# A change to a kernel

A Trainium2 kernel in Tile. Each change is traced through the code before it is run; then its result is given, and at the end why.

## The inputs

From the reference program:

~~~python
D_MODEL = 1024
BATCH = 1
SEQ = 256
DEPTH = 2
BLOCK = 128
HEAD_DIM = 64
N_HEADS_FOX = 16
N_HEADS_DIL = 16
WIDTH_FOX = N_HEADS_FOX * HEAD_DIM
WIDTH_DIL = N_HEADS_DIL * HEAD_DIM
DIL_PATTERNS = ((128, 1), (512, 4), (2048, 16))
N_HEADS_RET = 4
RET_QK_DIM = 256
RET_V_DIM = 512
RET_CHUNK = 128
ROT_BASE = 10000.0
EPS = 1e-6
NEG = -1e30
N_EVEN = (DEPTH + 1) // 2
N_ODD = DEPTH // 2
EVEN_IN = 4 * WIDTH_FOX + N_HEADS_FOX + 4 * WIDTH_DIL
EVEN_MIX = WIDTH_FOX + WIDTH_DIL
ODD_IN = 2 * N_HEADS_RET * RET_QK_DIM + 2 * N_HEADS_RET * RET_V_DIM
ODD_MIX = N_HEADS_RET * RET_V_DIM
f32 = jnp.float32
N_HEADS = 8
N_KV = 2
HPG = N_HEADS // N_KV
ATTN_W = N_HEADS * HEAD_DIM
KV_W = N_KV * HEAD_DIM
CONV_CH = D_MODEL - ATTN_W
CONV_W = 3
D_MIX = ATTN_W + CONV_CH
CMP_BLOCK = 32
CMP_STRIDE = 16
CMP_HIDDEN = 256
SEL_BLOCK = 64
SEL_TOPN = 16
WINDOW = 512
WIN_QBLOCK = 128
SEL_QCHUNK = 64
D_FF = 2816
N_EXPERTS = 8
TOP_K = 2
D_FF_EXPERT = 1408
N_DENSE = (DEPTH + 1) // 2
def setup_inputs(seed=0):
    out = dict(first_inputs(seed))
    for name, value in second_inputs(seed + 1).items():
        if name != "x":
            out[name + "_2"] = value
    return out
def setup_inputs(seed=0):
    import zlib
    import numpy as np
    out = dict(_drawn_inputs(seed))
    spreads = {}
    factors = {'even_norm': 4.29, 'cmp_pos_2': 4.638, 'cmp_b1_2': 8.0, 'cmp_b2_2': 8.0, 'odd_norm': 8.0}
    for name, (base, spread) in spreads.items():
        noise = np.random.default_rng([zlib.crc32(name.encode()), seed]).standard_normal(out[name].shape)
        drawn = base * np.exp(spread * noise) if base else spread * noise
        out[name] = jnp.asarray(drawn.astype(out[name].dtype))
    for name, factor in factors.items():
        out[name] = (out[name] * factor).astype(out[name].dtype)
    return out
~~~

## The kernel

This version passes the check below. Parts that the changes do not touch are left out, as marked.

~~~python
# ... lines 1 to 5 stand in the diff
from concourse import mybir
F32 = mybir.dt.float32
F32R = mybir.dt.float32r
BF = mybir.dt.bfloat16
I32 = mybir.dt.int32
AF = mybir.ActivationFunctionType
ALU = mybir.AluOpType
AX = mybir.AxisListType.X
S, D = 256, 1024
NEG = -1e30
# ... lines 16 to 27 stand in the diff
            t = self.raw_p.tile([128, 2048], F32, name="w_raw")
            self.nc.sync.dma_start(t[:, :ap.shape[1]], ap)
            self.raw[self.loaded] = (t, ap.shape[1])
            self.loaded += 1
    def split(self, upto):
        while self.split_to < min(upto, len(self.src)):
            self.load(self.split_to + 1)
            t, w = self.raw.pop(self.split_to)
            hi = self.hi_p.tile([128, 2048], F32R, name="w_hi")
            lo = self.lo_p.tile([128, 2048], F32R, name="w_lo")
            n = 2048 // self.pieces
# ... lines 39 to 52 stand in the diff
class Side:
    def __init__(self):
        self.queue, self.active = [], []
        self.every, self.count, self.ticks, self.delay = 1, 0, 0, 1
    def add(self, gen):
        self.queue.append([gen, self.ticks + self.delay])
    def run(self, it):
        it[1] += 1
        it[2] = next(it[0], "end")
# ... lines 62 to 67 left out
    def pump(self):
        self.count += 1
        if self.count % self.every == 0:
            self.advance()
    def advance(self):
# ... lines 73 to 76 left out
        if self.queue and self.ticks > self.queue[0][1] and (not self.active or self.active[-1][1] >= 3):
            self.active.append([self.queue.pop(0)[0], 0, None])
# ... lines 79 to 81 left out
            self.pre()
            self.advance()
class Stack:
    def __init__(self, nc, tc, ctx, a, out, order, dbg=None):
        self.nc, self.tc, self.a, self.out, self.dbg = nc, tc, a, out, dbg or {}
        self.const = ctx.enter_context(tc.tile_pool(name="const", bufs=1))
        self.wpools = [ctx.enter_context(tc.tile_pool(name=n, bufs=b))
# ... lines 89 to 95 stand in the diff
        self.pend = []
    def bank(self, shape):
        return self.ps.tile(shape, F32, name="ps")
    def small(self, w, name, dt=F32):
        return self.sm.tile([128, w], dt, name=name)
    def spare(self):
        return self.wpools[0].tile([128, 2048], F32, name="w_raw")[:].rearrange("p (t d) -> p t d", t=2)
    def rows(self, *aps, queue=None):
        t = self.spare()
        for i, ap in enumerate(aps):
            (queue or self.nc.gpsimd).dma_start(t[:, i, :], bass.AP(tensor=ap.tensor, offset=ap.offset,
                                                                  ap=[[0, 128], [1, D]]))
        return [t[:, i, :] for i in range(len(aps))]
    def mm3(self, out, l, r, start, stop):
        t = self.nc.tensor
        t.matmul(out, l[0], r[0], start=start, stop=False, skip_group_check=True)
        t.matmul(out, l[0], r[1], start=False, stop=False, skip_group_check=True)
        t.matmul(out, l[1], r[0], start=False, stop=stop, skip_group_check=True)
    def evac(self):
        self.side.pre()
        for f in self.pend:
            f()
        self.pend = []
    def feature_unit(self, done, chunks=2):
        self.evac()
        w = [t[:, :1024 * chunks].rearrange("p (k c) -> p k c", k=8) for t in self.W.next()]
        ps = self.bank([128, 2, S])
        for c in range(chunks):
            for k in range(8):
                self.mm3(ps[:, c, :], [t[:, k, c * 128:(c + 1) * 128] for t in w],
# ... lines 126 to 167 stand in the diff
        x, y, t = self.small(1, "rs_x"), self.small(1, "rs_y"), self.small(1, "rs_t")
        v.tensor_scalar(x[:], var, 0.5 * mul, 0.5 * eps, op0=ALU.mult, op1=ALU.add)
        yi = y[:].bitcast(I32)
        v.tensor_single_scalar(yi, x[:].bitcast(I32), 1, op=ALU.logical_shift_right)
        v.tensor_scalar(yi, yi, -1, 0x5f3759df - (1 << 22) - (1 << 31), op0=ALU.mult, op1=ALU.add)
        for _ in range(3):
            v.scalar_tensor_tensor(t[:], y[:], y[:], x[:], op0=ALU.mult, op1=ALU.mult)
            v.scalar_tensor_tensor(y[:], t[:], 1.5, y[:], op0=ALU.subtract, op1=ALU.mult)
# ... lines 176 to 178 left out
    def add_to_x(self, tt, acc, factor):
        for n, d in enumerate(self.halves()):
            xs = self.x[:, tt, d]
            if factor == 1.0:
                self.nc.vector.tensor_add(xs, xs, acc[n][:])
            else:
                self.nc.vector.scalar_tensor_tensor(xs, xs, factor, acc[n][:], op0=ALU.mult, op1=ALU.add)
    def rms(self, tt, g, out):
        xs = self.x[:, tt, :]
        ss = self.small(1, "ss")
        self.nc.scalar.activation(out, xs, AF.Square, accum_out=ss[:])
# ... lines 190 to 196 stand in the diff
        st = self.sm.tile([128, 2, 6], F32, name="ln_st")
        for n, d in enumerate(self.halves()):
            if acc is not None:
                v.scalar_tensor_tensor(xs[:, d], xs[:, d], ALPHA, acc[n][:], op0=ALU.mult, op1=ALU.add)
            if rms is not None:
                v.tensor_mul(xs[:, d], xs[:, d], rms[0][:, d])
            v.bn_stats(st[:, n, :], xs[:, d])
        mv = self.small(2, "ln_mv")
        v.bn_aggr(mv[:], st[:])
        if rms is None:
            r = self.rsqrt(mv[:, 1:2], 1.0, 1e-5)
        else:
            v.scalar_tensor_tensor(mv[:, 1:2], rms[1], 1e-5, mv[:, 1:2], op0=ALU.mult, op1=ALU.add)
# ... lines 210 to 230 stand in the diff
    def scores(self, q, kz, extra):
        S1, S0 = self.bank([128, 2, 256]), self.bank([128, 2, 128])
        for i, (a, b) in enumerate(((0, 0), (0, 1), (1, 0))):
            self.nc.tensor.matmul(S1[:], q[a][:, 128:256], kz[b][:], start=i == 0, stop=False, skip_group_check=True)
        extra(S1, S0, 1)
        for i, (a, b) in enumerate(((0, 0), (0, 1), (1, 0))):
            self.nc.tensor.matmul(S0[:], q[a][:, 0:128], kz[b][:, :, 0:128], start=i == 0, stop=False,
# ... lines 238 to 244 left out
    def softmax(self, P, S1, S0, gate=None):
# ... lines 246 to 251 left out
        for p, src, o in ((P1, S1, 0), (P0, S0, 2)):
            for h in range(2):
                s.activation(p[:, h, :], src[:, h, :], AF.Exp, bias=mx[:, o + h:o + h + 1],
# ... lines 255 to 259 left out
        for h in range(2):
            v.tensor_scalar(P1[:, h, :], P1[:, h, :], rs[:, h:h + 1], None, op0=ALU.mult)
            s.activation(P0[:, h, :], P0[:, h, :], AF.Copy, scale=rs[:, 2 + h:3 + h])
        return P1, P0
    def transpose_p(self, P, P1, P0):
        T1, T0 = self.bank([128, 2, 2, 128]), self.bank([128, 2, 128])
# ... lines 266 to 280 left out
    def setup(self, dm):
        nc, a, c = self.nc, self.a, self.const
        self.x = c.tile([128, 2, D], F32, name="x")
        self.xs = self.spare()
        cst = c.tile([128, 328], F32, name="cst")
        g, = self.rows(a["even_norm"], queue=nc.scalar)
        for tt in range(2):
# ... lines 288 to 290 left out
        self.W.load(RAW - 2)
# ... lines 292 to 295 left out
        self.xT = [c.tile([128, 8, S], F32R, name=f"xT{i}") for i in range(2)]
        for tt in range(2):
            self.rms(tt, g, self.xs[:, tt, :])
        nc.vector.tensor_copy(self.identr[:], self.ident)
        nc.vector.tensor_copy(self.cm[:], cst[:, 128:256])
    def even(self):
        nc, a, tc = self.nc, self.a, self.tc
        with ExitStack() as ctx:
# ... lines 304 to 323 left out
            self.split_into(dm[0][:], dm[1][:], dmf[:])
            def fa_done(ps):
                z, ab, u, l = (self.xs[0:16, 0, S * i:S * i + S] for i in range(4))
                v = nc.vector
                v.tensor_scalar(z, ps[0:16, 0, :], bf[:], None, op0=ALU.add)
                v.scalar_tensor_tensor(ab, z, -1.0, z, op0=ALU.mult, op1=ALU.min)
                nc.scalar.activation(ab, ab, AF.Exp)
                v.tensor_scalar(u, ab, 1.0, None, op0=ALU.add)
                nc.scalar.activation(l, u, AF.Ln)
                v.tensor_scalar(u, u, -1.0, None, op0=ALU.add)
                v.tensor_sub(ab, ab, u)
                v.tensor_scalar(u, u, 1.0, None, op0=ALU.add)
# ... lines 336 to 338 left out
                v.scalar_tensor_tensor(l, z, 0.0, l, op0=ALU.min, op1=ALU.subtract)
                v.memset(u, 1.0)
                v.tensor_tensor_scan(z, u, l, 0.0, op0=ALU.mult, op1=ALU.subtract)
                self.split_into(cc[0][:], cc[1][:], z)
# ... lines 343 to 362 left out
            pairs, vs, gs = {}, {}, {}
            self.side.every = 2
            def qk_done(i, ps):
                q = [io.tile([128, S], F32R, name=f"q{j}") for j in range(2)]
                self.split_into(q[0][:], q[1][:], ps[:, 0, :], 0.125)
                kz = kzs[i % 2]
                for g in range(2):
                    r = slice(64 * g, 64 * g + 64)
                    self.split_into(kz[0][r, g, :], kz[1][r, g, :], ps[r, 1, :])
                pairs[i] = (q, kz)
            def v_done(i, ps):
                t = io.tile([128, 2, S], F32, name="v")
                nc.scalar.activation(t[:], ps[:], AF.Copy)
                vs[i] = t
            def g_done(i, ps):
                th = io.tile([128, 2, S], F32, name="th", bufs=1)
                nc.scalar.activation(th[:], ps[:], AF.Tanh, scale=0.5)
                t = io.tile([128, 2, S], F32, name="g")
                nc.vector.scalar_tensor_tensor(t[:], th[:], 1.0, ps[:], op0=ALU.add, op1=ALU.mult)
                gs[i] = t
            def attend(i, ch):
                q, kz = pairs.pop(i)
# ... lines 385 to 389 left out
                yield
                o = self.o.tile([128, S], F32, name="o")
                vt = vs[ch // 2][:].rearrange("p t (c h d) -> p t c h d", c=2, h=2)[:, :, ch % 2]
                self.pv(o, PT, vt[:, 0], vt[:, 1], True, True)
                yt = P.tile([128, S], F32, name="y", bufs=1)
                nc.vector.scalar_tensor_tensor(yt[:], o[:], 0.5, gs[ch // 2][:, ch % 2, :], op0=ALU.mult, op1=ALU.mult)
                self.split_into(y[0][:, ch, :], y[1][:, ch, :], yt[:])
# ... lines 397 to 403 stand in the diff
                    for e in range(2):
                        ch = 2 * b + e
                        self.feature_unit(lambda ps, ch=ch: (qk_done(ch, ps), self.side.add(attend(ch, ch))))
            g, = self.rows(a["odd_norm"])
            part = lambda c: [t[:, c, :] for t in y]
            acc = self.out_units(list(range(8, 16)), part)
            self.side.drain()
# ... lines 411 to 417 stand in the diff
        nc, a, tc, v = self.nc, self.a, self.tc, self.nc.vector
        with ExitStack() as ctx:
            self.sm = ctx.enter_context(tc.tile_pool(name="sm", bufs=4))
            big = ctx.enter_context(tc.tile_pool(name="l1", bufs=1))
            y = [big.tile([128, 16, S], F32R, name=f"y{i}") for i in range(2)]
            cs = big.tile([128, 2, S], F32, name="cs")
            nc.gpsimd.dma_start(cs[:], a["cossin"])
# ... lines 425 to 428 left out
            def rot_done(key, ps):
# ... lines 430 to 435 left out
                self.split_into(p[0][:], p[1][:], r[:])
                qk[key] = p
            def v_done(c, ps):
                if c == 0:
                    vs[0] = [io.tile([128, 2, 512], F32R, name=f"v{j}") for j in range(2)]
                d = slice(256 * c, 256 * c + 256)
                self.split_into(vs[0][0][:, :, d], vs[0][1][:, :, d], ps[:])
            def g_done(h, c, ps):
                if c == 0:
                    gs[h] = io.tile([128, 2, 512], F32, name="gs", bufs=2)
                th = io.tile([128, 2, S], F32, name="rt")
                nc.scalar.activation(th[:], ps[:], AF.Tanh, scale=0.5)
                v.scalar_tensor_tensor(gs[h][:, :, 256 * c:256 * c + 256], th[:], 1.0, ps[:], op0=ALU.add, op1=ALU.mult)
                if c == 1:
                    ready.add(h)
            def retain(h, q, k, vv):
                st = self.bank([128, 2, S])
                for sb in range(2):
                    for j in range(2):
                        l = [t[:, j, sb * 128:(sb + 1) * 128] for t in k]
                        self.mm3(st[:, sb, :], l, [t[:, j, :] for t in q], j == 0, j == 1)
# ... lines 457 to 462 left out
                self.split_into(Ap[0][:], Ap[1][:], A[:])
                yield
                o = [self.bank([128, 512]) for _ in range(2)]
                for tt, b, sb, first, last in ((0, 0, 0, True, True), (1, 1, 0, True, False), (1, 2, 1, False, True)):
                    self.mm3(o[tt][:], [t[:, b, :] for t in Ap], [t[:, sb, :] for t in vv], first, last)
                yield
                yn = io.tile([128, 2, 512], F32, name="yn")
                for tt in range(2):
# ... lines 471 to 474 left out
                    v.scalar_tensor_tensor(mr[:], mv[:, 0:1], -1.0, r[:], op0=ALU.mult, op1=ALU.mult)
                    nc.scalar.activation(yn[:, tt, :], o[tt][:], AF.Identity, bias=mr[:], scale=r[:])
                while h not in ready:
                    yield
                for tt in range(2):
                    v.scalar_tensor_tensor(yn[:, tt, :], yn[:, tt, :], 0.5, gs[h][:, tt, :], op0=ALU.mult, op1=ALU.mult)
                    ps = self.bank([128, 4, 128])
                    for c in range(4):
                        nc.tensor.transpose(ps[:, c, :], yn[:, tt, c * 128:(c + 1) * 128], self.ident)
                    d = slice(tt * 128, (tt + 1) * 128)
# ... lines 485 to 503 stand in the diff
                ms = self.small(1, "ms")
# ... lines 505 to 512 stand in the diff
        with ExitStack() as ctx:
            self.sm = ctx.enter_context(tc.tile_pool(name="sm", bufs=4))
            big = ctx.enter_context(tc.tile_pool(name="mx", bufs=1))
            cv = ctx.enter_context(tc.tile_pool(name="conv", bufs=1))
            P = ctx.enter_context(tc.tile_pool(name="mxp", bufs=2))
            two = lambda n, sh, dt=F32R, pool=None: [(pool or big).tile(sh, dt, name=f"{n}{j}") for j in range(2)]
            yc, q = two("yc", [128, 4, S]), two("q", [128, 4, S])
# ... lines 520 to 531 left out
            def q_done(j, ps):
                self.split_into(q[0][:, 2 * j:2 * j + 2, :], q[1][:, 2 * j:2 * j + 2, :], ps[:], 0.125)
            def k_done(ps):
                for i, n in enumerate(("s", "w")):
                    for g in range(2):
                        r = slice(64 * g, 64 * g + 64)
                        self.split_into(kz[n][0][r, g, :], kz[n][1][r, g, :], ps[r, i, :])
            def v_done(ps):
                s.activation(vv[:], ps[:], AF.Copy)
            def gates_done(ps):
                th = cv.tile([32, S], F32, name="t")
                s.activation(th[:], ps[0:32, 0, :], AF.Tanh, scale=0.5)
                pt = self.bank([128, 2, 32])
                for tt in range(2):
                    nc.tensor.transpose(pt[:, tt, :], th[:, tt * 128:(tt + 1) * 128], self.ident[0:32, 0:32])
                v.tensor_scalar(gt[:], pt[:], 0.5, 0.5, op0=ALU.mult, op1=ALU.add)
# ... lines 548 to 571 left out
            def bg_done(j, ps):
                for i in range(2):
# ... lines 574 to 576 left out
                    v.tensor_scalar(t[:], z[:, 2:S + 2], wc[:, c, 2:3], None, op0=ALU.mult)
                    v.scalar_tensor_tensor(t[:], z[:, 1:S + 1], wc[:, c, 1:2], t[:], op0=ALU.mult, op1=ALU.add)
                    v.scalar_tensor_tensor(t[:], z[:, 0:S], wc[:, c, 0:1], t[:], op0=ALU.mult, op1=ALU.add)
                    v.tensor_mul(t[:], t[:], ps[:, i, :])
                    self.split_into(yc[0][:, c, :], yc[1][:, c, :], t[:])
            with tc.tile_pool(name="cmp", bufs=1) as cp:
                win = [two(f"win{c}", [128, 578], pool=cp) for c in range(2)]
                Z = two("Z", [128, 640], pool=cp)
# ... lines 585 to 600 left out
                def c_done(ps):
                    for c in range(2):
                        wb = cp.tile([128, 2, 16, 8], F32, name="wb")
                        wf = cp.tile([128, 16, 2, 15], F32, name="wf")
                        for g in range(2):
                            for par in range(2):
                                src = ps[64 * g:64 * g + 64, c, par::2].rearrange("p (m b) -> p m b", b=8)
                                dst = wb[64 * par:64 * par + 64, g]
                                if par:
                                    s.activation(dst, src, AF.Copy)
                                else:
                                    v.tensor_copy(dst, src)
# ... lines 613 to 617 left out
                        self.split_into(win[c][0][:, 0:480], win[c][1][:, 0:480],
                                        wf[:].rearrange("p j g n -> p (j g n)"))
                hid = [cp.tile([32, 2, 256], F32, name=f"hid{j}") for j in range(2)]
                def hidden(c):
                    hp = self.bank([128, 256])
                    for h in range(2):
                        self.evac()
                        w = [t[:].rearrange("p (k c) -> p k c", k=8) for t in self.W.next()]
                        for k in range(8):
                            j = 30 * (8 * h + k)
                            self.mm3(hp[:], [t[:, j:j + 128] for t in win[c]], [t[:, k, :] for t in w],
# ... lines 629 to 631 left out
                def gelu():
                    x, u = (h[:] for h in hid)
                    v.tensor_mul(u, x, x)
                    v.tensor_scalar(u, u, 0.044715, 1.0, op0=ALU.mult, op1=ALU.add)
                    v.tensor_mul(u, u, x)
                    s.activation(u, u, AF.Tanh, scale=0.7978845608028654)
                    v.scalar_tensor_tensor(u, u, 1.0, x, op0=ALU.add, op1=ALU.mult)
                    ps = self.bank([128, 2, 2, 32])
# ... lines 640 to 643 left out
                    s.activation(hT[:], ps[:], AF.Copy, scale=0.5)
                def compressed():
                    kp = self.bank([128, 15])
# ... lines 647 to 651 left out
                    v.tensor_scalar(kf[:], kp[:], b2k[:], None, op0=ALU.add)
                    for g in range(2):
                        r = slice(64 * g, 64 * g + 64)
                        hi, lo = (t[r, 64 * g:64 * g + 576].rearrange("p (a b) -> p a b", b=144)[:, :, 0:15] for t in Z)
                        src = kf[r, None, :].to_broadcast([64, 4, 15])
                        s.activation(hi, src, AF.Copy)
                        v.tensor_sub(lo, src, hi.bitcast(F32))
# ... lines 659 to 664 left out
                    vp = self.bank([128, 64])
# ... lines 666 to 673 left out
                def cmp_scores():
                    ps = self.bank([128, S])
                    for p in range(4):
                        self.mm3(ps[:], [t[:, 128 * p:128 * p + 128] for t in Z], [t[:, p, :] for t in q], p == 0, p == 3)
                    sc = cp.tile([128, S], F32, name="sc")
                    s.activation(sc[:], ps[:], AF.Copy)
                    pt = self.bank([128, 2, 8, 16])
# ... lines 681 to 692 left out
                    v.reciprocal(sm[:], sm[:])
                    v.tensor_mul(sm[:], sm[:], gt[:, :, 0:8])
                    for tt in range(2):
                        v.tensor_mul(e[:, tt], e[:, tt], sm[:, tt, :, None].to_broadcast([128, 8, 16]))
                        v.tensor_mul(e[:, tt], e[:, tt], self.cmm[:, tt, None, :].to_broadcast([128, 8, 16]))
                    pb = self.bank([128, S])
                    for tt in range(2):
# ... lines 700 to 706 stand in the diff
                self.feature_unit(gates_done, 1)
                self.side.every = 2
                for p in range(4):
                    for kind in ("s", "w"):
                        self.side.add(attend(p, kind))
                self.feature_unit(c_done)
                for c in range(2):
                    hidden(c)
                gelu()
                for j in range(2):
                    for c in (2 * j, 2 * j + 1):
                        self.feature_unit(lambda ps, c=c: uc_done(c, ps))
                        if j == 0:
                            (compressed, cmp_scores)[c]()
                    self.feature_unit(lambda ps, j=j: bg_done(j, ps))
            g, b = self.rows(a["ln1_g_2"][l], a["ln1_b_2"][l])
            self.evac()
            part = lambda c: [t[:, c % 4, :] for t in (q if c < 4 else yc)]
            acc = self.out_units([4, 5, 6, 7], part)
            self.side.drain()
            for p in range(4):
                o = self.o.tile([128, S], F32, name="o")
# ... lines 729 to 735 stand in the diff
        with ExitStack() as ctx:
            self.sm = ctx.enter_context(tc.tile_pool(name="sm", bufs=4))
            big = ctx.enter_context(tc.tile_pool(name="ff", bufs=1))
            io = ctx.enter_context(tc.tile_pool(name="ffio", bufs=2))
            h = [big.tile([128, 22, S], F32R, name=f"h{i}") for i in range(2)]
            def up_done(j, ps):
                th = io.tile([128, S], F32, name="th")
                nc.scalar.activation(th[:], ps[:, 0, :], AF.Tanh, scale=0.5)
                v.scalar_tensor_tensor(th[:], th[:], 1.0, ps[:, 0, :], op0=ALU.add, op1=ALU.mult)
                v.scalar_tensor_tensor(th[:], th[:], 0.5, ps[:, 1, :], op0=ALU.mult, op1=ALU.mult)
                self.split_into(h[0][:, j, :], h[1][:, j, :], th[:])
            def up_tokens(j, ps):
                th = io.tile([128, 2, 128], F32, name="th")
                pt = self.bank([128, S])
                nc.scalar.activation(th[:], ps[:, :, 0:128], AF.Tanh, scale=0.5)
                v.scalar_tensor_tensor(th[:], th[:], 1.0, ps[:, :, 0:128], op0=ALU.add, op1=ALU.mult)
                v.scalar_tensor_tensor(th[:], th[:], 0.5, ps[:, :, 128:256], op0=ALU.mult, op1=ALU.mult)
# ... lines 753 to 767 stand in the diff
        with ExitStack() as ctx:
            self.sm = ctx.enter_context(tc.tile_pool(name="sm", bufs=4))
            big = ctx.enter_context(tc.tile_pool(name="moe", bufs=1))
            io = ctx.enter_context(tc.tile_pool(name="moeio", bufs=2))
            big_ = lambda n, sh, dt=F32: big.tile([128] + sh, dt, name=n)
            iota, before, lower = big_("iota", [S]), big_("before", [2, 128], BF), big_("lower", [8, 8])
            nc.gpsimd.dma_start(iota[:], a["iota"])
# ... lines 775 to 779 left out
            def route(ps):
# ... lines 781 to 783 left out
                pt = self.bank([128, 2, 32])
# ... lines 785 to 808 left out
                pp = self.bank([128, 3, 8])
# ... lines 810 to 815 left out
                v.scalar_tensor_tensor(slot[:], pp[:, 0:2, :], 1.0, sel[:], op0=ALU.add, op1=ALU.mult)
                v.tensor_scalar(slot[:], slot[:], -1.0, None, op0=ALU.add)
                v.reduce_max(mx[:, 0:1], pp[:, 2, :], axis=AX)
                v.tensor_copy(most[:], mx[:, 0:1])
            self.feature_unit(route, 1)
            self.evac()
            hp = [t[:].rearrange("p k s -> p (k s)").rearrange("p (t d) -> p t d", t=2) for t in self.xT]
            self.split_into(hp[0], hp[1], self.x[:])
            nc.gpsimd.tensor_scalar(self.x[:], self.x[:], ALPHA, None, op0=ALU.mult)
            xe = {}
            def gather(e, base):
# ... lines 827 to 832 left out
                xt = [[io.tile([128, 8, 128], F32R, name=f"xe{j}", bufs=3) for j in range(2)] for _ in range(2)]
                for k in range(0, 8, 2):
                    ps = self.bank([128, 2, 2, 128])
# ... lines 836 to 841 left out
                    for i in range(2):
                        self.split_into(xt[i][0][:, k:k + 2], xt[i][1][:, k:k + 2], ps[:, :, i])
                    yield
                DT, gs = io.tile([128, 2, 2, 128], F32R, name="DT"), self.small(2, "gs")
                pt, pg = self.bank([128, 2, 2, 128]), self.bank([128, 2])
# ... lines 847 to 856 left out
            def up(W, e):
                x, _, _ = xe[e]
                he = hes[e] = io.tile([128, 11, 128], F32, name="he")
                for j in range(0, 11, 2):
                    n = min(2, 11 - j)
                    ps = self.bank([128, 2, 2, 128])
                    for i in range(n):
                        w = [t[:].rearrange("p (k c) -> p k c", k=8) for t in W.next()]
                        for k in range(8):
                            self.mm3(ps[:, i], [t[:, k, :] for t in x], [t[:, k, :] for t in w], k == 0, k == 7)
                        self.side.pump()
                    th = io.tile([128, 2, 128], F32, name="th")
                    s.activation(th[:, :n], ps[:, :n, 0, :], AF.Tanh, scale=0.5)
                    v.scalar_tensor_tensor(th[:, :n], th[:, :n], 1.0, ps[:, :n, 0, :], op0=ALU.add, op1=ALU.mult)
                    v.scalar_tensor_tensor(he[:, j:j + n], th[:, :n], 0.5, ps[:, :n, 1, :], op0=ALU.mult, op1=ALU.mult)
                    yield
            def down(W, e):
                he = hes.pop(e)
                hT = [io.tile([128, 11, 128], F32R, name=f"hT{j}", bufs=1) for j in range(2)]
                for c in range(0, 11, 4):
                    n = min(4, 11 - c)
                    ps = self.bank([128, 4, 128])
                    for i in range(n):
                        nc.tensor.transpose(ps[:, i, :], he[:, c + i, :], self.ident)
                    self.split_into(hT[0][:, c:c + n], hT[1][:, c:c + n], ps[:, :n])
                acc = [self.bank([128, 512]) for _ in range(2)]
                for c in range(0, 11, 2):
                    n = min(2, 11 - c)
                    w = [t[:, :1024 * n].rearrange("p (k c) -> p k c", k=n) for t in W.next()]
                    for k in range(n):
                        for i in range(2):
                            self.mm3(acc[i][:], [t[:, c + k, :] for t in hT], [t[:, k, i * 512:(i + 1) * 512] for t in w],
                                     c + k == 0, c + k == 10)
                    self.side.pump()
                return acc
            def scatter(e, acc, direct=False):
                _, DT, gs = xe.pop(e)
                y = [io.tile([128, D], F32R, name=f"ye{j}", bufs=1) for j in range(2)]
                for i in range(2):
                    d = slice(512 * i, 512 * i + 512)
                    s.activation(y[0][:, d], acc[i][:], AF.Copy, scale=gs)
                    v.scalar_tensor_tensor(y[1][:, d], acc[i][:], gs, y[0][:, d].bitcast(F32), op0=ALU.mult,
                                           op1=ALU.subtract)
                yield
                for i in range(2):
                    d = slice(512 * i, 512 * i + 512)
                    for tt in range(2):
                        ps = self.bank([128, 512])
# ... lines 905 to 909 left out
                        else:
                            t = io.tile([128, 512], F32, name="part")
                            s.activation(t[:], ps[:], AF.Copy)
                            nc.gpsimd.tensor_add(self.x[:, tt, d], self.x[:, tt, d], t[:])
            def experts(W, base):
                for _ in gather(0, base):
                    pass
                run = up(W, 0)
                for e in range(8):
                    if e % 2 and e < 7:
                        self.side.add(gather(e + 1, base))
                    for _ in run:
                        pass
                    self.side.drain()
                    if e < 7:
                        run = up(W, e + 1)
                        next(run)
                    self.side.add(scatter(e, down(W, e), e == 7))
                self.side.drain()
            first = self.W.used
# ... lines 930 to 936 stand in the diff
                nc.sync.dma_start(self.out[tt * 128:(tt + 1) * 128, :], self.x[:, tt, :])
def run_all(nc, tc, a, out, order, dbg=None, upto=99):
    with ExitStack() as ctx:
        k = Stack(nc, tc, ctx, a, out, order, dbg)
        k.even()
        if upto >= 1:
            k.odd()
# ... lines 944 to 954 left out
def _rows(w, chunks):
    return np.concatenate([w[c * 128:(c + 1) * 128] for c in chunks], axis=1)
def _sl(a, n):
    return slice(a, a + n)
def even_weights(i):
# ... lines 960 to 962 left out
    for half in (1, 0):
        q = 4112 if half else 0
        k, v, g = (q + 1024, q + 2048, q + 3072)
        for j in range(4):
            us.append(_cols(w, _sl(v + 256 * j, 256)))
            if half and j == 0:
                us.append(_cols(w, _sl(4096, 16), zero))
            us.append(_cols(w, _sl(g + 256 * j, 256)))
            for e in (2 * j, 2 * j + 1):
                us.append(_cols(w, _sl(q + 128 * e, 128), _sl(k + 128 * e, 128)))
    us += [_rows(wo, (c, c + 1)) for c in list(range(8, 16, 2)) + list(range(0, 8, 2))]
    return us
def odd_weights(i):
    w, wo = i["odd_w_in"][0], i["odd_w_out"][0]
    us = []
    for h in range(4):
        v, g = 2048 + 512 * h, 4096 + 512 * h
        us += [_cols(w, _sl(v, 256)), _cols(w, _sl(v + 256, 256))]
        for q in (256 * h, 1024 + 256 * h):
            us.append(_cols(w, slice(q, q + 256, 2), slice(q + 1, q + 256, 2)))
        us += [_cols(w, _sl(g, 256)), _cols(w, _sl(g + 256, 256))]
    return us + [_rows(wo, (c, c + 1)) for c in range(0, 16, 2)]
def mixer_weights(i, l):
# ... lines 986 to 994 left out
    for j in range(2):
        us += [_cols(w, _sl(u + 128 * e, 128), _sl(c + 128 * e, 128)) for e in (2 * j, 2 * j + 1)]
        us.append(_cols(w, _sl(b + 256 * j, 256)))
# ... lines 998 to 1003 left out
def moe_weights(i):
    us = [_cols(np.concatenate([i["moe_router_2"][0], np.zeros((D, 120), np.float32)], axis=1), slice(None))]
    last = []
    for e in range(8):
# ... lines 1008 to 1010 left out
        us += up[:2] + last + up[2:]
        last = [_rows(d, (c, c + 1)) for c in range(0, 10, 2)] + [_rows(d, (10,))]
    return us + last
# ... lines 1014 to 1036 left out
def layout(i, upto=99):
# ... lines 1038 to 1049 left out
    for n in ("ln_in_g_2", "ln_in_b_2", "ln1_g_2", "ln1_b_2", "ln2_g_2", "ln2_b_2", "cmp_b1_2"):
# ... lines 1051 to 1063 left out
def kernel(**inputs):
    import concourse.bacc as bacc
    from concourse.bass_utils import run_bass_kernel_spmd
# ... lines 1067 to 1075 left out
~~~

## The check

Each version is built for the chip and then run in the instruction-level simulator with its race detector on. The run must end, and the outputs must be finite and agree with the reference within bounds. A version can fail by a data race, a semaphore race, a deadlock, NaN or inf, wrong values, a read of memory that it has not written, or a refusal by the build. The simulator fills memory that was never written with NaN and refuses most reads of bytes that still belong to an earlier tile. Tile gives a tile its slot at its first write; tiles of one tag take their slots in the order in which the code first writes them, while other ready work may be reordered; a deadlock over slots is found when the kernel is built. The race detector takes semaphore waits and drains, with what follows from them, as order. Queue order serves between TensorE's matmuls and transposes, except in the row-tile case below; on another engine it does not order a compute instruction's write after an earlier compute instruction's read, whatever the distance. It also counts as data races, when nothing orders them, two engines on one PSUM bank and 32-partition quadrant, reads included; two matmuls from different row tiles of one tiling mode into one bank and quadrant; and two Pool instructions in which different Q7 cores both read or both write the same 16 partitions, the cores being counted from each operand's start partition. A wait on an engine's compute instruction covers its earlier compute instructions. Most reads of SBUF or PSUM bytes last written under another tensor's name are refused, padding included.

## Change 1, to the kernel above

~~~diff
--- before.py
+++ after.py
@@ -1,5 +1,5 @@
 import math
-from contextlib import ExitStack
+from contextlib import ExitStack, nullcontext
 import numpy as np
 import concourse.bass as bass
 import concourse.tile as tile
@@ -16,12 +16,12 @@
 ALPHA = 4 ** 0.25
 RAW, HILO, AHEAD = 5, 4, 2
 class Weights:
-    def __init__(self, nc, pools, src):
-        self.nc, self.src = nc, src
+    def __init__(self, tc, pools, src):
+        self.tc, self.nc, self.src = tc, tc.nc, src
         self.raw_p, self.hi_p, self.lo_p = pools
         self.raw, self.parts = {}, {}
         self.loaded = self.split_to = self.used = 0
-        self.pieces = 2
+        self.pieces, self.after = 2, None
     def load(self, upto):
         while self.loaded < min(upto, len(self.src)):
             ap = self.src[self.loaded]
@@ -39,14 +39,17 @@
             for c in range(0, w, n):
                 d = slice(c, min(c + n, w))
                 self.nc.scalar.activation(hi[:, d], t[:, d], AF.Copy)
-                self.nc.vector.tensor_sub(lo[:, d], t[:, d], hi[:, d].bitcast(F32))
+                with self.tc.issue_after(self.after.ins) if self.after else nullcontext():
+                    self.nc.vector.tensor_sub(lo[:, d], t[:, d], hi[:, d].bitcast(F32))
             self.parts[self.split_to] = (hi, lo)
             self.split_to += 1
             self.load(self.split_to + RAW)
     def ahead(self):
         self.split(self.used + 1 + AHEAD)
-    def next(self):
-        self.ahead()
+    def next(self, ahead=True):
+        if ahead:
+            self.ahead()
+        self.split(self.used + 1)
         p = self.parts.pop(self.used)
         self.used += 1
         return p
@@ -89,7 +92,7 @@
                        for n, b in (("w_raw", RAW), ("w_hi", HILO), ("w_lo", HILO))]
         full, half = iter(range(a["wts"].shape[0])), iter(range(a["wth"].shape[0]))
         self.src = [a["wts"][next(full)] if w == 2048 else a["wth"][next(half)] for w in order]
-        self.W = Weights(nc, self.wpools, self.src)
+        self.W = Weights(tc, self.wpools, self.src)
         self.ps = ctx.enter_context(tc.tile_pool(name="ps", bufs=7, space=bass.MemoryType.PSUM))
         self.o = ctx.enter_context(tc.tile_pool(name="po", bufs=1, space=bass.MemoryType.PSUM))
         self.side = Side()
@@ -126,42 +129,52 @@
                          [t[:, k, :] for t in self.xT], k == 0, k == 7)
             self.side.pump()
         self.pend.append(lambda: done(ps))
-    def token_unit(self, done):
+    def token_units(self, *dones):
         self.evac()
-        w = [t[:].rearrange("p (k c) -> p k c", k=8) for t in self.W.next()]
-        ps = self.bank([128, 2, S])
+        ps, ws = [], []
         for tt in range(2):
-            for k in range(8):
-                self.mm3(ps[:, tt, :], [t[:, k, tt * 128:(tt + 1) * 128] for t in self.xT],
-                         [t[:, k, :] for t in w], k == 0, k == 7)
-            self.side.pump()
-        self.pend.append(lambda: done(ps))
-    def out_units(self, chunks, parts, acc=None, done=None):
+            for i in range(len(dones)):
+                if tt == 0:
+                    ws.append([t[:].rearrange("p (k c) -> p k c", k=8) for t in self.W.next()])
+                    ps.append(self.bank([128, 2, S]))
+                for k in range(8):
+                    self.mm3(ps[i][:, tt, :], [t[:, k, tt * 128:(tt + 1) * 128] for t in self.xT],
+                             [t[:, k, :] for t in ws[i]], k == 0, k == 7)
+                self.side.pump()
+        for done, p in zip(dones, ps):
+            self.pend.append(lambda done=done, p=p: done(p))
+    def out_units(self, chunks, parts, acc=None, done=None, last=4):
         first = acc is None
         if first:
             acc = [[self.bank([128, 512]) for _ in range(2)] for _ in range(2)]
         pairs = [chunks[i:i + 2] for i in range(0, len(chunks), 2)]
-        weights = lambda: [t[:].rearrange("p (k c) -> p k c", k=2) for t in self.W.next()]
-        for i, pair in enumerate(pairs[:-2] if done else pairs):
+        view = lambda ts: [t[:].rearrange("p (k c) -> p k c", k=2) for t in ts]
+        def mm(tt, n, w, k, c, stop):
+            self.mm3(acc[tt][n][:], [t[:, tt * 128:(tt + 1) * 128] for t in parts(c)],
+                     [t[:, k, n * 512:(n + 1) * 512] for t in w], first and c == chunks[0], stop)
+        for pair in pairs[:-last] if done else pairs:
             self.evac()
-            w = weights()
+            w = view(self.W.next())
             for tt in range(2):
                 for k, c in enumerate(pair):
-                    l = [t[:, tt * 128:(tt + 1) * 128] for t in parts(c)]
                     for n in range(2):
-                        self.mm3(acc[tt][n][:], l, [t[:, k, n * 512:(n + 1) * 512] for t in w],
-                                 first and i == 0 and k == 0, False)
+                        mm(tt, n, w, k, c, False)
                 self.side.pump()
         if done:
             self.evac()
-            ws = [weights(), weights()]
+            ws = [view(self.W.next(False)) for _ in pairs[-last:]]
+            units = list(zip(ws, pairs[-last:]))
             for tt in range(2):
+                for w, pair in units[:-1]:
+                    for k, c in enumerate(pair):
+                        for n in range(2):
+                            mm(tt, n, w, k, c, False)
+                w, pair = units[-1]
                 for n in range(2):
-                    for w, pair in zip(ws, pairs[-2:]):
-                        for k, c in enumerate(pair):
-                            self.mm3(acc[tt][n][:], [t[:, tt * 128:(tt + 1) * 128] for t in parts(c)],
-                                     [t[:, k, n * 512:(n + 1) * 512] for t in w], False, c == pairs[-1][-1])
-                done(tt, acc[tt])
+                    for k, c in enumerate(pair):
+                        mm(tt, n, w, k, c, c == chunks[-1])
+                self.W.after = done(tt, acc[tt])
+                self.W.split(self.W.used + (2 if tt == 0 else 3))
         return acc
     def rsqrt(self, var, mul, eps):
         v = self.nc.vector
@@ -190,7 +203,8 @@
         r = self.rsqrt(ss[:], 1.0 / D, 1e-6)
         for n, d in enumerate(self.halves()):
             self.nc.vector.scalar_tensor_tensor(out[:, d], xs[:, d], r[:], g[:, d], op0=ALU.mult, op1=ALU.mult)
-            self.transpose_half(tt, n, out[:, d])
+            ins = self.transpose_half(tt, n, out[:, d])
+        return ins
     def layer_norm(self, tt, g, b, acc=None, transpose=True, rms=None):
         v = self.nc.vector
         xs = self.x[:, tt, :]
@@ -210,21 +224,21 @@
             r = self.rsqrt(mv[:, 1:2], 1.0, 0.0)
         for n, d in enumerate(self.halves()):
             v.scalar_tensor_tensor(xs[:, d], xs[:, d], mv[:, 0:1], g[:, d], op0=ALU.subtract, op1=ALU.mult)
-            v.scalar_tensor_tensor(xs[:, d], xs[:, d], r[:], b[:, d], op0=ALU.mult, op1=ALU.add)
+            ins = v.scalar_tensor_tensor(xs[:, d], xs[:, d], r[:], b[:, d], op0=ALU.mult, op1=ALU.add)
             if transpose:
-                self.transpose_half(tt, n, xs[:, d])
+                ins = self.transpose_half(tt, n, xs[:, d])
+        return ins
     def split_into(self, hi, lo, src, scale=1.0):
         self.nc.scalar.activation(hi, src, AF.Copy, scale=scale)
         if scale == 1.0:
-            self.nc.vector.tensor_sub(lo, src, hi.bitcast(F32))
-        else:
-            self.nc.vector.scalar_tensor_tensor(lo, src, scale, hi.bitcast(F32), op0=ALU.mult, op1=ALU.subtract)
+            return self.nc.vector.tensor_sub(lo, src, hi.bitcast(F32))
+        return self.nc.vector.scalar_tensor_tensor(lo, src, scale, hi.bitcast(F32), op0=ALU.mult, op1=ALU.subtract)
     def transpose_half(self, tt, n, src):
         ps = self.bank([128, 4, 128])
         for k in range(4):
             self.nc.tensor.transpose(ps[:, k, :], src[:, k * 128:(k + 1) * 128], self.ident)
         d = slice(tt * 128, (tt + 1) * 128)
-        self.split_into(self.xT[0][:, 4 * n:4 * n + 4, d], self.xT[1][:, 4 * n:4 * n + 4, d], ps[:])
+        return self.split_into(self.xT[0][:, 4 * n:4 * n + 4, d], self.xT[1][:, 4 * n:4 * n + 4, d], ps[:])
     def dump(self, name):
         if name in self.dbg:
             self.nc.gpsimd.dma_start(self.dbg[name].rearrange("(t p) d -> p t d", p=128), self.x[:])
@@ -397,7 +411,7 @@
             for half in (1, 0):
                 for j in range(4):
                     b = half * 4 + j
-                    self.token_unit(lambda ps, b=b: v_done(b, ps))
+                    self.token_units(lambda ps, b=b: v_done(b, ps))
                     if b == 4:
                         self.feature_unit(fa_done, 1)
                     self.feature_unit(lambda ps, b=b: g_done(b, ps))
@@ -411,7 +425,7 @@
             self.xs = self.spare()
             def done(tt, acc):
                 self.add_to_x(tt, acc, 1.0)
-                self.rms(tt, g, self.xs[:, tt, :])
+                return self.rms(tt, g, self.xs[:, tt, :])
             self.out_units(list(range(0, 8)), part, acc, done)
         self.dump("d0")
     def odd(self):
@@ -485,19 +499,18 @@
                     self.split_into(y[0][:, 4 * h:4 * h + 4, d], y[1][:, 4 * h:4 * h + 4, d], ps[:])
                     yield
             for h in range(4):
-                for c in range(2):
-                    self.token_unit(lambda ps, c=c: v_done(c, ps))
+                self.token_units(*(lambda ps, c=c: v_done(c, ps) for c in range(2)))
                 for key in ("q", "k"):
                     self.feature_unit(lambda ps, key=key: rot_done(key, ps))
                 self.evac()
                 self.side.add(retain(h, qk["q"], qk["k"], vs[0]))
                 for c in range(2):
-                    self.token_unit(lambda ps, h=h, c=c: g_done(h, c, ps))
+                    self.token_units(lambda ps, h=h, c=c: g_done(h, c, ps))
             self.evac()
             gf, = self.rows(a["final_norm"])
             gi, bi = self.rows(a["ln_in_g_2"], a["ln_in_b_2"])
             part = lambda c: [t[:, c, :] for t in y]
-            acc = self.out_units(list(range(0, 12)), part)
+            acc = self.out_units(list(range(0, 8)), part)
             self.side.drain()
             def done(tt, acc):
                 self.add_to_x(tt, acc, 1.0)
@@ -505,8 +518,8 @@
                 sq = io.tile([128, D], F32, name="yn")
                 nc.scalar.activation(sq[:], self.x[:, tt, :], AF.Square, accum_out=ms[:])
                 v.tensor_scalar(ms[:], ms[:], 1.0 / D, 1e-6, op0=ALU.mult, op1=ALU.add)
-                self.layer_norm(tt, gi, bi, rms=(gf, ms[:]))
-            self.out_units(list(range(12, 16)), part, acc, done)
+                return self.layer_norm(tt, gi, bi, rms=(gf, ms[:]))
+            self.out_units(list(range(8, 16)), part, acc, done)
         self.dump("d2")
     def mixer(self, l):
         nc, a, tc, v, s = self.nc, self.a, self.tc, self.nc.vector, self.nc.scalar
@@ -700,7 +713,7 @@
                         nc.tensor.transpose(pb[:, tt * 128:(tt + 1) * 128], e[:, tt].rearrange("p h n -> p (h n)"),
                                             self.ident)
                     s.activation(PcT[:], pb[:], AF.Copy)
-                self.token_unit(v_done)
+                self.token_units(v_done)
                 for j in range(2):
                     self.feature_unit(lambda ps, j=j: q_done(j, ps))
                 self.feature_unit(k_done)
@@ -729,7 +742,7 @@
                 nc.tensor.matmul(o[:], vblk[:, p].rearrange("p g d -> p (g d)"), PcT[:], start=True, stop=True)
                 v.tensor_add(osum[:, p, :], osum[:, p, :], o[:])
                 self.split_into(q[0][:, p, :], q[1][:, p, :], osum[:, p, :])
-            self.out_units([0, 1, 2, 3], part, acc, lambda tt, acc: self.layer_norm(tt, g, b, acc))
+            self.out_units([0, 1, 2, 3], part, acc, lambda tt, acc: self.layer_norm(tt, g, b, acc), 2)
         self.dump(f"d{3 + 2 * l}")
     def ffn(self):
         nc, a, tc, v = self.nc, self.a, self.tc, self.nc.vector
@@ -753,15 +766,12 @@
                 for tt in range(2):
                     nc.tensor.transpose(pt[:, tt * 128:(tt + 1) * 128], th[:, tt, :], self.ident)
                 self.split_into(h[0][:, j, :], h[1][:, j, :], pt[:])
-            for j in range(22):
-                if j < 2:
-                    self.token_unit(lambda ps, j=j: up_tokens(j, ps))
-                else:
-                    self.feature_unit(lambda ps, j=j: up_done(j, ps))
+            self.token_units(*(lambda ps, j=j: up_tokens(j, ps) for j in range(2)))
+            for j in range(2, 22):
+                self.feature_unit(lambda ps, j=j: up_done(j, ps))
             g, b = self.rows(a["ln2_g_2"][0], a["ln2_b_2"][0])
             part = lambda c: [t[:, c, :] for t in h]
-            acc = self.out_units(list(range(18)), part)
-            self.out_units(list(range(18, 22)), part, acc, lambda tt, acc: self.layer_norm(tt, g, b, acc))
+            self.out_units(list(range(22)), part, done=lambda tt, acc: self.layer_norm(tt, g, b, acc))
         self.dump("d4")
     def moe(self):
         nc, a, tc, v, s = self.nc, self.a, self.tc, self.nc.vector, self.nc.scalar
@@ -930,7 +940,7 @@
             experts(self.W, 0)
             rv = nc.values_load(most[0:1, 0:1])
             with tc.If(rv > 128):
-                experts(Weights(nc, self.wpools, self.src[first:]), 128)
+                experts(Weights(tc, self.wpools, self.src[first:]), 128)
             g, b = self.rows(a["ln2_g_2"][1], a["ln2_b_2"][1], queue=nc.sync)
             for tt in range(2):
                 self.layer_norm(tt, g, b, transpose=False)
~~~

### Trace

1. The hunks, in order.
 - Imports gain `nullcontext`.
 - `Weights` takes `tc` and gains `after`. The low-part `tensor_sub` is wrapped in `issue_after(self.after.ins)`. `next(False)` skips the look-ahead. Tags: `w_raw` (5 slots), `w_hi` and `w_lo` (4 each).
 - `token_unit` becomes `token_units`, holding up to two weight units and two banks.
 - `out_units` holds the last 4 units (2 in the mixer), sets `self.W.after = done(tt, acc[tt])`, then calls `self.W.split` ahead.
 - `rms`, `layer_norm`, `split_into` and `transpose_half` return an instruction.
 - Call sites follow in even, odd, mixer, ffn and moe.

2. Returned objects. `split_into` returns the VectorE `tensor_sub` or `scalar_tensor_tensor`, and `transpose_half` passes it up. `rms`, `layer_norm` and both kinds of `done` return the last one. `after` is therefore a VectorE instruction, on the same engine as the wrapped `tensor_sub`. The edge makes every later weight `tensor_sub` go behind the end of that `done`. The ScalarE `activation` for `hi` gets no edge.

3. `token_units` slots. With two dones (odd, ffn), `next()` is called for unit u, then u+1, with look-ahead to u+4 exclusive. Units u..u+3 fill 4 `w_hi` slots, and none of the splits needs a slot held by u itself. Two banks of 7 are taken per call. `ps[:, tt]` for tt = 0 and 1 are two groups in one bank, but group 0 is finished when group 1 starts with `first_mm`, so cleared bits do no harm. With i interleaved, the two units use different banks. Values come out as before.

4. `out_units` numerics. `first and c == chunks[0]` sets start on the first chunk for each n, and each acc is its own bank. In even, `acc` is passed in, so first is False and accumulation continues. In ffn, chunks 0..21 give 11 pairs; 7 run in the loop and 4 are held, with start only at c = 0 in the loop. Stop is at `chunks[-1]`. Every chunk is counted once per tt and n.

5. `w_hi` slots at the tail, in even. Call the four units of the first call A0..A3, the held ones u0..u3, and the first odd units u4 and later. `next()` for A3 splits to u1. `next(False)` does nothing for u0 and u1, then splits u2 and u3. That makes 4 live units, filling `HILO`. After `done(0)`, `split(used + 2)` with used = u4 writes u4 and u5, which need the slots of u0 and u1. Those are released by the tt = 1 matmuls, traced later. Does this alone lock? The tt = 1 matmuls read the already split `ws`, their own two acc banks and `y`. None of them needs u4, so other ready work can pass and the slot comes free.

6. `w_raw` slots at the same place. Each split ends in `self.load(self.split_to + RAW)`: splitting u_k loads through u_(k+5). After u3 is split, `split_to` is u4 and the loads traced run through u8. `spare()` draws from the same tag: `g, = self.rows(a["odd_norm"])` took one slot before A0, and `rms` reads it in `done(0)` and `done(1)`. Live after the split of u3: u4, u5, u6, u7 and g, which are 5 tiles in 5 slots. The load of u8 must wait for a release, and only u4's raw tile can come first, since g stays until `done(1)`.

7. Next tile of the tag. `self.xs = self.spare()` stands just before `def done`, so this xs is a new `w_raw` tile. Its first write is in `rms` inside `done(0)`: `activation(out, xs, AF.Square, accum_out=ss[:])`. First writes in a tag keep code order, so xs comes after u8. It needs two releases: u4 for u8's load, u5 for xs.

8. Who releases u4's raw tile? Its accessors are the load, the `activation`, and `tensor_sub(lo..., t..., hi...)`. That `tensor_sub` is traced in `self.W.split(...)` after `self.W.after = done(0, ...)`, so it carries the edge to the last VectorE instruction of `done(0)`. That instruction splits the transposes of xs. The chain is:
 - u4's `tensor_sub` is after the end of `done(0)`;
 - the end of `done(0)` is after the first write of xs;
 - the first write of xs is after a slot that u8 takes before it;
 - u8's slot is after u4's raw release, which is after u4's `tensor_sub`.

 This is a cycle. Could relaxed order rescue it? Even with xs ahead of u8, u4..u7 and g fill all 5 slots, and every one of them waits on the end of `done(0)` or later.

9. Is the count consistent with the passing code? There, two units were held and the look-ahead split u4 and u5 before `done`, with loads through u10. xs then waited for u6 and u7 to be split. Those splits needed only the `w_hi` slots of u2 and u3, freed by the tt = 1 matmuls, and their `tensor_sub` had no edge to `done`. They could be scheduled ahead of xs. The new edge takes that escape away.

10. Other tails. Odd, mixer and ffn run `layer_norm` on `self.x`; their row tiles are written before the tail and `done` first-writes no `w_raw` tile, so no such ring arises. The second `Weights` in moe starts with `after` None. In `experts(self.W, 0)` the edge points to an old instruction.

11. Weighing. Races and values close, since Tile places the waits and the sums are unchanged. The slot ring in even's tail does not depend on the schedule: raw slots, the xs first write and the new VectorE edge close on each other. The build is expected to report a deadlock over slots.

Verdict before the run: it deadlocks (chance of passing: 8 in 100).

### Result

The version deadlocked.

~~~text
DeadlockException: Deadlock detected!
Tile w_raw_3185 (needed by I-3186, InstDMACopy from kernel.py::29) is waiting for a slot of tag 'w_raw' (without tag= or offset=, a tile's tag is its name) of pool 'w_raw' (bufs=5); all of that tag's slots are held by w_raw_2928, w_raw_3010, w_raw_3083, w_raw_3135, w_raw_3177.
If the tiles on a line above must be live at the same time, raise bufs= for their tag or give some of them another tag.
  line 1082, in kernel: with tile.TileContext(nc) as tc:
~~~

## Trying a fix

Step 8 found the ring. `w_raw_3185` is u8's load at line 29; 2928 is g, and 3010, 3083, 3135, 3177 are u4 to u7. The repair can free `xs` of needing a slot. g's `rows` tile has an unused half, which fits one row tile and keeps every edge.

~~~diff
--- before.py
+++ after.py
@@ -106,5 +106,5 @@
     def rows(self, *aps, queue=None):
         t = self.spare()
-        for i, ap in enumerate(aps):
+        for i, ap in enumerate(ap for ap in aps if ap is not None):
             (queue or self.nc.gpsimd).dma_start(t[:, i, :], bass.AP(tensor=ap.tensor, offset=ap.offset,
                                                                   ap=[[0, 128], [1, D]]))
@@ -419,12 +419,11 @@
                         ch = 2 * b + e
                         self.feature_unit(lambda ps, ch=ch: (qk_done(ch, ps), self.side.add(attend(ch, ch))))
-            g, = self.rows(a["odd_norm"])
+            g, xs = self.rows(a["odd_norm"], None)
             part = lambda c: [t[:, c, :] for t in y]
             acc = self.out_units(list(range(8, 16)), part)
             self.side.drain()
-            self.xs = self.spare()
             def done(tt, acc):
                 self.add_to_x(tt, acc, 1.0)
-                return self.rms(tt, g, self.xs[:, tt, :])
+                return self.rms(tt, g, xs)
             self.out_units(list(range(0, 8)), part, acc, done)
         self.dump("d0")
~~~

`done(0)` then writes only a tile that already has its slot, so it ends, u4's subtraction follows and u8 loads. The two row tiles share the half; the second Square waits for the first one's transposes. No space is added. The remaining risks are a later reader of `self.xs` in left-out lines and a second ring at the odd, mixer or ffn tail, where the printed `done` functions first write no `w_raw` tile. Chance of passing: 84 in 100.

The patched version passed the check.

The pass confirms that the first write of `xs` closed the ring; the patched version was not run on a chip. The patch cures the fault and keeps every `issue_after` edge. It gives up the overlap of the second row tile's Square with the first one's transposes. "writes only a tile that already has its slot" is false: `done(0)` also first-writes `self.small` tiles and PSUM banks, though no new `w_raw` tile.

## Why change 1 failed

The deciding rule is first-write slot order, stated with the check: a tile gets its slot at its first write, and tiles of one tag take slots in the order in which the code first writes them, not in the order of their `tile()` calls. Before the change, the weight subtractions had no edge to `done`, so raw slots could come free before the first write of `xs`.

On a chip. The build stops while the instructions are being ordered, so no program exists and nothing reaches a chip.

The trace in hindsight. Steps 6 to 8 decided it. The message confirms the tag, five holders and a load DMA as the waiter. It does not name units, but the order in which the code writes them identifies them. Step 9's account of the earlier kernel recounts correctly. Step 10's claim about the other tails stands, since the patched version keeps the edge there, leaves their code alone and passes.

To carry over. When an ordering edge is added behind an instruction, list the pool tiles that instruction's chain writes for the first time, and check whether their slots depend on releases that the same edge delays.
